# A change to a kernel

A Trainium2 kernel in Tile. Each change is traced through the code before it is run; then its result is given, and at the end why.

## The inputs

From the reference program:

~~~python
D_MODEL = 2048
BATCH = 1
SEQ = 256
DEPTH = 1
GRID_W = 64
CTX_LEN = 256
GLA_HEADS = 8
GLA_DK = 64
GLA_DV = 128
GLA_RANK = 16
GLA_TAU = 16.0
GLA_CHUNK = 64
DIFF_HEADS = 8
DIFF_DQK = 64
DIFF_DV = 128
D_FF = 5632
CONV_W = 3
Q_BLOCK = 128
ROPE_THETA = 10000.0
EPS = 1e-6
GLA_QK = GLA_HEADS * GLA_DK
GLA_V = GLA_HEADS * GLA_DV
DIFF_QK = DIFF_HEADS * 2 * DIFF_DQK
DIFF_V = DIFF_HEADS * DIFF_DV
IN_SIZES = [GLA_QK, GLA_QK, GLA_V, GLA_V, GLA_RANK, GLA_RANK, DIFF_QK, DIFF_QK, DIFF_V]
D_IN = sum(IN_SIZES)
IN_OFFSETS = [int(v) for v in np.cumsum(IN_SIZES)[:-1]]
kernel_name = "hybrid_gla_diffattn_convffn_dit_block"
~~~

The reference program's inputs, by name, type and shape:

~~~text
x: float32 [1, 256, 2048]
c: float32 [1, 2048]
ctx: float32 [1, 256, 2048]
c_ctx: float32 [2048]
w_ada: float32 [1, 2048, 12288]
b_ada: float32 [1, 12288]
norm1_w: float32 [1, 2048]
w_in: float32 [1, 2048, 6176]
w_a_up_f: float32 [1, 16, 512]
b_a_f: float32 [1, 512]
w_a_up_b: float32 [1, 16, 512]
b_a_b: float32 [1, 512]
gla_onorm_w: float32 [1, 128]
diff_qnorm_w: float32 [1, 64]
diff_knorm_w: float32 [1, 64]
lambda_q1: float32 [1, 64]
lambda_k1: float32 [1, 64]
lambda_q2: float32 [1, 64]
lambda_k2: float32 [1, 64]
diff_onorm_w: float32 [1, 128]
w_proj_gla: float32 [1, 1024, 2048]
w_proj_diff: float32 [1, 1024, 2048]
w_gate: float32 [1, 2048, 4096]
b_gate: float32 [1, 4096]
w_out: float32 [1, 2048, 2048]
norm2_w: float32 [1, 2048]
w_up: float32 [1, 2048, 11264]
conv_w: float32 [1, 3, 11264]
conv_b: float32 [1, 11264]
w_down: float32 [1, 5632, 2048]
~~~

## The kernel

This version passes the check below. Parts that the changes do not touch are left out, as marked.

~~~python
import math
from contextlib import ExitStack
import numpy as np
import concourse.bass as bass
import concourse.tile as tile
from concourse import mybir
F32 = mybir.dt.float32
F32R = mybir.dt.float32r
BF16 = mybir.dt.bfloat16
U8 = mybir.dt.uint8
AF = mybir.ActivationFunctionType
ALU = mybir.AluOpType
AX = mybir.AxisListType
PSUM = bass.MemoryType.PSUM
P = 128
D = 2048
T = 256
KT = D // P
HEADS = 8
DK = 64
DV = 128
RANK = 16
NPAIR = HEADS // 2
FF = 5632
FT = FF // P
GRID_W = 64
EPS = 1e-6
LAM_INIT = 0.8 - 0.6 * math.exp(-0.3 * 0)
GQ, GK, GV, GR, GA, DQ, DKO, DVO = 0, 512, 1024, 2048, 3072, 3104, 4128, 5152
LEVELS = [64, 32, 16, 8, 4, 2, 1]
C0 = 480
CR = (HEADS * DV - C0) // 2
NGK = 2
PSH = 4
PSH2 = 4
SCP = (0,1,3,6)
SWW = 32 + C0 + (NGK + 1) * P
UPS = 6
NRM = [(0, 0)] * 2 + [(j, j + 1) for j in range(12)] + [(12, 14), (14, 16)]
_VEC = {}
_o = 0
for _n, _w in [("b_ada", 96), ("norm1", 16), ("norm2", 16), ("ba", 8), ("gonorm", 1), ("qnorm", 1),
               ("knorm", 1), ("donorm", 1), ("b_gate", 32), ("lam", 256), ("conv_w", 3 * 2 * FT),
               ("conv_b", 2 * FT)]:
    _VEC[_n] = (_o, _w)
    _o += _w
NVEC = _o
NV1 = _VEC["lam"][0]
def _cols(w, cols):
    k = w.shape[0]
    return np.ascontiguousarray(w[:, cols].reshape(k // P, P, -1).transpose(1, 0, 2))
def _tiles(w, starts):
    k = w.shape[0]
    return np.ascontiguousarray(
        np.stack([w[:, s:s + P].reshape(k // P, P, P).transpose(1, 0, 2) for s in starts]))
def _vec_tiles(v):
    return v.reshape(-1, P).T
def _lay_out(i):
    a = {}
    x, ctx = np.asarray(i["x"])[0], np.asarray(i["ctx"])[0]
    w_ada = np.asarray(i["w_ada"])[0]
    w_in = np.asarray(i["w_in"])[0]
    both = np.concatenate([x.T, ctx.T], axis=1)
    a["xt"] = np.ascontiguousarray(both.reshape(KT, P, 2 * T).transpose(1, 0, 2))
    c2 = np.stack([np.asarray(i["c"])[0], np.asarray(i["c_ctx"])])
    a["crow"] = c2.reshape(1, 2 * D)
    a["ccol"] = np.ascontiguousarray(c2.reshape(2, KT, P).transpose(2, 1, 0))
    g1 = np.empty((2, KT // 2, P, 2 * D), w_ada.dtype)
    for q, g in np.ndindex(2, KT // 2):
        w = w_ada[:, q * D + 2 * g * P:q * D + 2 * (g + 1) * P]
        if q == 0 or g in SCP:
            g1[q, g] = w.reshape(KT, P, 2 * P).transpose(1, 0, 2).reshape(P, 2 * D)
        else:
            g1[q, g] = w.T.reshape(2, P, D).transpose(1, 0, 2).reshape(P, 2 * D)
    a["w_sh1"], a["w_sc1"] = g1
    a["w_ada"] = np.ascontiguousarray(w_ada[:, 2 * D:].T.reshape(64, P, D))
    sweep = list(range(GA, GA + 32)) + list(range(GV, GV + C0)) + list(range(GK, GK + NGK * P)) + list(range(DKO, DKO + P))
    a["w_sw"] = np.ascontiguousarray(w_in[:, sweep].reshape(KT, P, SWW))
    v1 = [w_in[:, GV + C0 + CR * j:GV + C0 + CR * (j + 1)] for j in range(2)]
    a["w_gv"] = np.ascontiguousarray(np.stack([w.reshape(8, 2, P, CR).transpose(0, 2, 1, 3) for w in v1]))
    v2 = [w_in[:, DVO + 512 * j:DVO + 512 * (j + 1)] for j in range(2)]
    a["w_dv"] = np.ascontiguousarray(np.stack([w.reshape(8, 2, P, 512).transpose(0, 2, 1, 3) for w in v2]))
    starts = ([GK + P * j for j in range(NGK, 4)] + [GQ + P * j for j in range(4)] + [DKO + P * j for j in range(1, 8)]
              + [DQ + P * j for j in range(8)] + [GR + P * j for j in range(8)])
    a["w_in"] = _tiles(w_in, starts)
    a["w_gate"] = _tiles(np.asarray(i["w_gate"])[0], range(0, 2 * D, P))
    pg, pd = np.asarray(i["w_proj_gla"])[0], np.asarray(i["w_proj_diff"])[0]
    a["w_proj"] = _tiles(np.concatenate([pg, pd], axis=0), range(0, D, P))
    a["w_out"] = _tiles(np.asarray(i["w_out"])[0], range(0, D, P))
    w_up = np.asarray(i["w_up"])[0]
    order = [s for j in range(FT) for s in (j * P, FF + j * P)]
    first = np.concatenate([w_up[:, s:s + P] for s in order[:UPS]], axis=1)
    a["w_up0"] = np.ascontiguousarray(first.reshape(KT, P, UPS * P))
    a["w_up"] = _tiles(w_up, order[UPS:])
    a["w_down"] = _tiles(np.asarray(i["w_down"])[0], range(0, D, P))
    wf, wb = np.asarray(i["w_a_up_f"])[0], np.asarray(i["w_a_up_b"])[0]
    wa = np.zeros((32, NPAIR, 2, P), wf.dtype)
    wa[:RANK, :, 0] = wf.reshape(RANK, NPAIR, P)
    wa[RANK:, :, 1] = wb.reshape(RANK, NPAIR, P)
    a["w_a"] = np.tile(wa, (3, 1, 1, 1))
    vec = {
        "b_ada": _vec_tiles(np.asarray(i["b_ada"])[0]),
        "norm1": _vec_tiles(np.asarray(i["norm1_w"])[0]),
# ... lines 104 to 106 left out
        "qnorm": np.tile(np.asarray(i["diff_qnorm_w"])[0], 2)[:, None],
        "knorm": np.tile(np.asarray(i["diff_knorm_w"])[0], 2)[:, None],
# ... lines 109 to 112 left out
        "lam": np.tile(np.concatenate([np.asarray(i[n])[0] for n in
# ... lines 114 to 122 left out
    sign = np.tile(np.repeat([-1.0, 1.0], 16), 2)[:, None]
    cos, sin = np.cos(ang), np.sin(ang) * sign
    rope = np.stack([np.tile(cos, (2, 1)), np.tile(sin, (2, 1))], axis=1)
# ... lines 126 to 133 left out
def layer_kernel(tc, I, out):
    nc = tc.nc
    V, S, G, PE = nc.vector, nc.scalar, nc.gpsimd, nc.tensor
    es = ExitStack()
    with es:
        cp = es.enter_context(tc.tile_pool(name="const", bufs=1))
        st = es.enter_context(tc.tile_pool(name="stream", bufs=1))
        hp = es.enter_context(tc.tile_pool(name="acts", bufs=1))
        ps = es.enter_context(tc.tile_pool(name="psum", bufs=1, space=PSUM))
        def acc_bank(name):
            return ps.tile([P, 512], F32, tag="acc", bufs=4, name=name)
        def aux_bank(name, j=0):
            return ps.tile([P, 512], F32, tag=f"aux{j}", bufs=2, name=name)
        ccol = cp.tile([P, KT, 2], F32, name="ccol")
        ident = cp.tile([P, P], F32, name="ident")
        bones = cp.tile([P, P], F32R, name="bones")
        ones = cp.tile([P, P], F32R, name="ones")
        vec = cp.tile([P, NVEC], F32, name="vec")
        rope = cp.tile([P, 2, T], F32, name="rope")
        masks = cp.tile([P, len(LEVELS), P], U8, name="masks")
        V.memset(ones.bitcast(F32), 1.0)
        epsb = cp.tile([P, 1], F32, name="epsb")
        V.memset(epsb, EPS)
        def vcol(name, j=0, n=1):
            o = _VEC[name][0] + j
            return vec[:, o:o + n]
        def after(later, earlier):
            tc.add_manual_dep(later.ins, earlier.ins.name,
                              mybir.DependencyInfo(mybir.DependencyClass.NoSync, mybir.DependencyReason.DATA),
                              reason="activation table order")
        def act_table(name, earlier):
            t = S.preload_act_table_set(name)
            for e in earlier:
                after(t, e)
            return t
# ... lines 169 to 171 left out
        def flush():
            while later:
                later.pop(0)()
        def split(raw, n):
            hi = st.tile([P, 512], F32R, tag="hi", bufs=4, name="whi")
            lo = st.tile([P, 512], F32R, tag="lo", bufs=4, name="wlo")
            copied[0] = S.copy(hi[:, :n], raw)
            splits[0] += 1
            e = G if splits[1] and splits[0] % splits[1] == 0 else V
            i = e.tensor_tensor(lo[:, :n], raw, hi[:, :n].bitcast(F32), op=ALU.subtract)
            if e is V:
                copied[1] = i
            return hi, lo
        def fetch(src, n):
            raw = st.tile([P, 1024], F32, tag="raw", bufs=4, name="wraw")
            nc.sync.dma_start(raw[:, :n], src)
            return raw
        def split_act(hi, lo, x):
            S.copy(hi, x)
            V.tensor_tensor(lo, x, hi.bitcast(F32), op=ALU.subtract)
        def col_tile(src, acts, b):
            nk = src.shape[1]
            for k0 in range(0, nk, 8):
# ... lines 195 to 198 left out
                for kk in range(kn):
# ... lines 200 to 203 left out
                    sl = slice(kk % 4 * P, (kk % 4 + 1) * P)
                    parts = [(b.rearrange("p (a b) -> p a b", a=2), whi, acts[k]), (b[:, T:], wlo, acts[k][:, 1, :])]
                    last = k == nk - 1
                    for o, w, act in parts[::-1] if last else parts:
                        PE.matmul(o, w[:, sl], act, start=k == 0 and w is whi, stop=last and w is whi)
        def added(dst, b):
            S.copy(dst, b[:, :T])
            V.tensor_tensor(dst, b[:, T:], dst, op=ALU.add)
        def row_tile(o, k, whi, wlo, sl, hi, lo, ts, first, last):
            PE.matmul(o, hi[k][:, ts], whi[:, sl], start=first, stop=False)
            PE.matmul(o, lo[k][:, ts], whi[:, sl], start=False, stop=False)
            PE.matmul(o, hi[k][:, ts], wlo[:, sl], start=False, stop=last)
        def newton_in(v, y, t, table=None):
            i = S.activation(y, v, AF.Ln)
            if table is not None:
                after(i, table)
            exps.append(S.activation(y, y, AF.Exp, scale=-0.5))
            V.tensor_tensor(t, v, y, op=ALU.mult)
            V.tensor_tensor(t, t, y, op=ALU.mult)
            V.scalar_tensor_tensor(y, t, -3.0, y, op0=ALU.add, op1=ALU.mult)
        def newton(pool, v, n, tag, table=None):
            y = pool.tile([P, n], F32, tag=tag + "y", name=tag + "y")
            t = pool.tile([P, n], F32, tag=tag + "t", name=tag + "t")
            newton_in(v[:, :n], y, t, table)
            return y
        exps = []
        A = [hp.tile([P, 2, T], F32R, name=f"A{k}") for k in range(KT)]
        B = [hp.tile([P, 2, T], F32R, tag=f"c{k}", name=f"B{k}") for k in range(KT)]
        C = []
        hl, hc = [([x[:, 1, :] for x in X], [x[:, 0, :] for x in X]) for X in (A, B)]
        def both_tile(b, k, whi, wlo, sl, first, last):
            for j, (hi, lo) in enumerate((hl, hc)):
                o = b[:, j * T:(j + 1) * T]
                PE.matmul(o, whi[:, sl], hi[k], start=first and j == 0, stop=False)
                PE.matmul(o, whi[:, sl], lo[k], start=False, stop=False)
                PE.matmul(o, wlo[:, sl], hi[k], start=False, stop=last and j == 1)
        cb = cp.tile([P, D], F32, name="cb")
        sweep = [acc_bank(f"sweep{j}") for j in range(4)] + [aux_bank(f"sweep{j}", 1 - j // 6) for j in range(4, 7)]
        with tc.tile_pool(name="first", bufs=1) as p1:
            def ada_slot():
                return p1.tile([P, 1024], F32, tag="ada", bufs=17, name="ada")
            rows = [st.tile([P, 1024], F32, tag="raw", bufs=4, name="row")[0:1, :] for _ in range(4)]
            nc.sync.dma_start(ccol, I["ccol"])
            cbc = p1.tile([P, D], F32, name="cbc")
            ccol_s = p1.tile([P, KT, 32], F32, name="ccol_s")
            sel = p1.tile([P, 2], F32, name="sel")
            ada = {}
            def load_ada(g):
                ada[g] = [ada_slot() for _ in range(8)]
                for q in range(8):
                    nc.sync.dma_start(ada[g][q], I["w_sh1" if q < 4 else "w_sc1"][g, :, q % 4 * 1024:(q % 4 + 1) * 1024])
            xt = [ada_slot().rearrange("p (a b) -> p a b", a=2) for _ in range(8)]
            for j in range(8):
                nc.sync.dma_start(xt[j], I["xt"][:, 2 * j:2 * j + 2, :])
            for q in range(4):
                nc.sync.dma_start(rows[q], I["crow"][:, q * 1024:(q + 1) * 1024])
            nc.sync.dma_start(ident, I["ident"])
            nc.sync.dma_start(vec[:, :NV1], I["vec"][:, :NV1])
            load_ada(0)
            for q in range(4):
                G.partition_broadcast((cb if q < 2 else cbc)[:, q % 2 * 1024:(q % 2 + 1) * 1024], rows[q])
            V.memset(ccol_s, 0.0)
            V.tensor_reduce(sel, ident.rearrange("p (a b) -> p b a", a=4)[:, :2, :], axis=AX.X, op=ALU.add)
            silus = [S.activation(ccol_s[:, :, :2], ccol, AF.Silu)]
            silus += [S.activation(t, t, AF.Silu) for t in (cb, cbc)]
            junk = p1.tile([P, 512], BF16, name="junk")
            sc_raw = p1.tile([P, KT, 2, 4], F32, name="sc_raw")
            b1 = p1.tile([P, KT], F32, name="b1")
            nw1 = p1.tile([P, KT], F32, name="nw1")
            quarters = [slice(q * 512, (q + 1) * 512) for q in range(4)]
            def ada_rows(w):
                ab = aux_bank("ab")
                for kk in range(KT):
                    j = 32 * (kk % 4)
                    PE.matmul(ab[j:j + 32, :T], ccol_s[:, kk, :], w[kk // 4][:, kk % 4 * T:(kk % 4 + 1) * T],
                              start=kk < 4, stop=kk >= KT - 4, tile_position=(0, j))
                row = p1.tile([P, T], F32, tag="row", bufs=1, name="row")
                S.copy(row, ab[:, :T])
                ab = aux_bank("abT")
                for u in range(2):
                    PE.matmul(ab[:, 2 * u:2 * u + 2], row[:, u * P:(u + 1) * P], sel, start=True, stop=True)
                return ab
            def shift(g):
                sh = p1.tile([P, 2, 2], F32, tag="sh", bufs=2, name="sh")
                ab = ada_rows(ada[g][:4])
                for u in range(2):
                    S.activation(sh[:, u], ab[:, 2 * u:2 * u + 2], AF.Identity, bias=vcol("b_ada", 2 * g + u))
                return sh
            def scale(g):
                sc = p1.tile([P, 2, 2], F32, tag="sc", bufs=2, name="sc")
                ab = ada_rows(ada[g][4:]) if g in SCP else None
                for u in range(2):
                    k = 2 * g + u
                    if g in SCP:
                        raw = ab[:, 2 * u:2 * u + 2]
                    else:
                        raw = sc[:, u]
                        for q in range(4):
                            w = ada[g][4 + 2 * u + q // 2][:, quarters[q % 2]]
                            V.tensor_tensor_reduce(junk, w, cb[:, quarters[q]], 1.0, 0.0, op0=ALU.mult,
                                                   op1=ALU.add, accum_out=sc_raw[:, k, 0, q:q + 1])
                            prod = p1.tile([P, 512], F32, tag="sq", bufs=3, name="prod")
                            G.tensor_tensor(prod, w, cbc[:, quarters[q]], op=ALU.mult)
                            S.activation(prod, prod, AF.Copy, accum_out=sc_raw[:, k, 1, q:q + 1])
                        V.tensor_reduce(raw, sc_raw[:, k], axis=AX.X, op=ALU.add)
                    V.tensor_scalar(sc[:, u], raw, b1[:, k:k + 1], nw1[:, k:k + 1], op0=ALU.add, op1=ALU.mult)
                return sc
            V.tensor_scalar(b1, vcol("b_ada", 16, 16), 1.0, None, op0=ALU.add)
            V.tensor_scalar(nw1, vcol("norm1", 0, 16), -0.5, None, op0=ALU.mult)
            ss = aux_bank("ss")
            sa = [p1.tile([P, 2 * T], F32, tag=t, name=f"sa_{t}") for t in ("n1y", "n1t")]
            for k in range(KT):
                xk = xt[k // 2][:, k % 2, :]
                if k < 2:
                    S.activation(sa[k], xk, AF.Square)
                    continue
                sq = p1.tile([P, 2 * T], F32, tag="sq", bufs=3, name="sq")
                if k % 4 == 3:
                    G.tensor_tensor(sq, xk, xk, op=ALU.mult)
                else:
                    S.activation(sq, xk, AF.Square)
                V.tensor_tensor(sa[k % 2], sa[k % 2], sq, op=ALU.add)
            V.tensor_tensor(sa[0], sa[0], sa[1], op=ALU.add)
            PE.matmul(ss, ones.bitcast(F32), sa[0], start=True, stop=True)
            v1 = p1.tile([P, 512], F32, tag="sq", bufs=3, name="v1")
            V.tensor_scalar(v1, ss, 1.0 / D, EPS, op0=ALU.mult, op1=ALU.add)
            z1 = newton(p1, v1, 512, "n1", act_table("natural_log_exp_and_others", silus))
            sh0, sc0 = shift(0), scale(0)
            def stage(g, sh, sc):
                for u in range(2):
                    k = 2 * g + u
                    xk = xt[g][:, u, :]
                    (V if k == 0 else G).tensor_tensor(xk, xk, z1, op=ALU.mult)
                    for j, (hi, lo) in enumerate((hl, hc)):
                        xj = xk[:, j * T:(j + 1) * T]
                        S.activation(xj, xj, AF.Identity, bias=sh[:, u, j:j + 1], scale=sc[:, u, j:j + 1])
                        split_act(hi[k], lo[k], xj)
            load_ada(1)
            stage(0, sh0, sc0)
            for k in range(KT):
                if k % 2 == 0 and k // 2 + 1 < KT // 2:
                    if k // 2 + 2 < KT // 2:
                        load_ada(k // 2 + 2)
                    stage(k // 2 + 1, shift(k // 2 + 1), scale(k // 2 + 1))
                raw = fetch(I["w_sw"][k], SWW)
                whi, wlo = split(raw[:, :32 + C0], 32 + C0)
                last = k == KT - 1
                for t in range(4):
                    hi, lo = (hl, hc)[t // 2]
                    row_tile(sweep[t][:, :32 + C0], k, whi, wlo, slice(0, 32 + C0), hi, lo,
                             slice((t % 2) * P, (t % 2 + 1) * P), k == 0, last)
                whi, wlo = split(raw[:, 32 + C0:SWW], SWW - 32 - C0)
                for g in range(3):
                    both_tile(sweep[4 + g], k, whi, wlo, slice(g * P, (g + 1) * P), k == 0, last)
        mraw = st.tile([P, 1024], F32, tag="raw", bufs=4, name="mraw")
        tc.keep_in_program_order(nc.sync.dma_start(mraw, I["masks"].rearrange("p a b -> p (a b)")))
        G.tensor_copy(masks.rearrange("p a b -> p (a b)"), mraw[:, :len(LEVELS) * P])
        G.tensor_copy(bones, mraw[:, len(LEVELS) * P:])
        tc.keep_in_program_order(nc.sync.dma_start(rope, I["rope"]))
        tc.keep_in_program_order(nc.sync.dma_start(vec[:, NV1:], I["vec"][:, NV1:]))
        r2 = es.enter_context(ExitStack())
        p2 = r2.enter_context(tc.tile_pool(name="mix", bufs=1))
        oy = [p2.tile([P, 2 * T + 4], F32, tag=f"oy{p}", name=f"oy{p}")[:, :2 * T] for p in range(NPAIR)]
        gr = [p2.tile([P, 2 * T + 4], F32, tag=f"gr{p}", name=f"gr{p}")[:, :2 * T] for p in range(NPAIR)]
        dk = [p2.tile([P, 2 * T + 4], F32, tag=f"dk{h}", name=f"dk{h}")[:, :2 * T] for h in range(HEADS)]
        def norm_tiles():
            return [tp.tile([P, 512], F32, tag=t, name=t) for t in ("nraw", "nsq", "hny", "hnt")]
        def sums(o, m, sq, halves=None):
            n = sq.shape[1]
            hi, lo = halves or split(sq, n)
            PE.matmul(o, m, hi[:, :n], start=True, stop=False)
            PE.matmul(o, m, lo[:, :n], start=False, stop=True)
        def heads_norm(b, wname, done, o, sq, y, t):
            n = o.shape[1]
            if n == T:
                added(o, b)
                S.activation(sq, o, AF.Square)
            else:
                S.activation(sq, b, AF.Square)
                S.copy(o, b)
            def rest():
                s = acc_bank("hss")
                sums(s[:, :n], bones, sq)
                V.tensor_scalar(sq, s[:, :n], 1.0 / DK, EPS, op0=ALU.mult, op1=ALU.add)
                newton_in(sq, y, t)
                V.scalar_tensor_tensor(o, o, wname, y, op0=ALU.mult, op1=ALU.mult)
                done(o)
            later.append(rest)
        def onormed(pool, dst, ob, w, halves=None):
            raw = pool.tile([P, T], F32, tag="oraw", name="oraw")
            sq = pool.tile([P, T], F32, tag="osq", name="osq")
# ... lines 395 to 402 left out
            v = pool.tile([P, T], F32, tag="osq", name="ov")
# ... lines 404 to 406 left out
        SHUF = [(j + 16) % 32 for j in range(32)]
        def roped(pool, dst, src, bufs=1):
            t = pool.tile([P, T], F32, tag="rt", bufs=bufs, name="rt")
            V.stream_shuffle(t, src, SHUF)
            G.tensor_tensor(t, t, rope[:, 1, :], op=ALU.mult)
            G.tensor_tensor(dst, src, rope[:, 0, :], op=ALU.mult)
            V.tensor_tensor(dst, dst, t, op=ALU.add)
        splits[1] = PSH
        nwt = cp.tile([P, 4], F32, name="nwt")
# ... lines 416 to 418 left out
        ada2 = cp.tile([P, 64, 2], F32, name="ada2")
        adav = cp.tile([P, 64], F32, name="adav")
        ada_at, ada_due, ada_raw, ada_pool = [0], [0.0], [], [st, 1]
        def ada_load():
            j, q = divmod(ada_at[0], 2)
            raw = ada_pool[0].tile([P, 1024], F32, tag="araw", bufs=ada_pool[1], name="araw")
            tc.keep_in_program_order(nc.sync.dma_start(raw, I["w_ada"][j, :, q * 1024:(q + 1) * 1024]))
            ada_raw.append((raw, j, q))
            ada_at[0] += 1
        def ada_dot():
            raw, j, q = ada_raw.pop(0)
            i = V.tensor_tensor_reduce(raw, raw, cb[:, q * 1024:(q + 1) * 1024], 1.0, 0.0, op0=ALU.mult,
                                       op1=ALU.add, accum_out=ada2[:, j, q:q + 1])
            if copied[1] is not None:
                after(i, copied[1])
        def ada_next(n):
            ada_due[0] += n
            while ada_at[0] < min(128, int(ada_due[0])):
                if len(ada_raw) == ada_pool[1]:
                    ada_dot()
                ada_load()
        def ada_buffers(pool, n):
            while ada_raw:
                ada_dot()
            ada_pool[:] = pool, n
        def ada_done(j0):
            assert ada_at[0] >= 2 * (j0 + 16)
            while ada_at[0] - len(ada_raw) < 2 * (j0 + 16):
                ada_dot()
            sl = slice(j0, j0 + 16)
            V.tensor_tensor(adav[:, sl], ada2[:, sl, 0], ada2[:, sl, 1], op=ALU.add)
            V.tensor_tensor(adav[:, sl], adav[:, sl], vcol("b_ada", 32 + j0, 16), op=ALU.add)
        tp = r2.enter_context(tc.tile_pool(name="ntmp", bufs=1))
        with tc.tile_pool(name="gla", bufs=1) as pg:
            gv = pg.tile([P, 4, HEADS * DV], F32, name="gv")
            gaT = pg.tile([96, 4 * P], F32R, name="gaT")
# ... lines 455 to 457 left out
            for t in range(4):
                g3 = pg.tile([P, 3, 32], F32, tag="g3", bufs=2, name="g3")
                V.tensor_copy(g3, sweep[t][:, :32].unsqueeze(1).to_broadcast([P, 3, 32]))
                PE.transpose(gb[:96, t * P:(t + 1) * P], g3.rearrange("p a b -> p (a b)"), ident)
                V.tensor_copy(gv[:, t, :C0], sweep[t][:, 32:32 + C0])
            for p in range(NGK):
                qk[p] = pg.tile([P, 3, T], F32, tag="qk", bufs=2, name="qk")
                S.copy(qk[p][:, 1:3, :].rearrange("p a b -> p (a b)"), sweep[4 + p])
            def dk_done(h, b):
                def keep(o):
                    S.copy(dk[h][:, T:], o[:, T:])
                    roped(tp, dk[h][:, :T], o[:, :T])
                heads_norm(b, nwt[:, 2:3], keep, *norm_tiles())
            dk_done(0, sweep[6])
            flush()
            S.copy(gaT, gb[:96, :])
            V.tensor_tensor(gaT[32:64], gb[32:64, :], gaT[32:64].bitcast(F32), op=ALU.subtract)
            def gv_chunk(j):
                banks = [acc_bank("gvb") for _ in range(4)]
                for q in range(8):
                    raw = fetch(I["w_gv"][j, q].rearrange("p a b -> p (a b)"), 2 * CR)
                    ada_next(0.5)
                    for a in range(2):
                        whi, wlo = split(raw[:, a * CR:(a + 1) * CR], CR)
                        k = 2 * q + a
                        for t in range(4):
                            hi, lo = (hl, hc)[t // 2]
                            row_tile(banks[t][:, :CR], k, whi, wlo, slice(0, CR), hi, lo,
                                     slice((t % 2) * P, (t % 2 + 1) * P), k == 0, k == KT - 1)
                o = C0 + CR * j
                for t in range(4):
                    S.copy(gv[:, t, o:o + CR], banks[t][:, :CR])
            def q_tile(p):
                ada_next(0.5)
                b = acc_bank("gq")
                col_tile(I["w_in"][4 - NGK + p], A, b)
                S.activation(qk[p][:, 0, :], b[:, :T], AF.Copy, scale=DK ** -0.5)
                V.scalar_tensor_tensor(qk[p][:, 0, :], b[:, T:], DK ** -0.5, qk[p][:, 0, :], op0=ALU.mult, op1=ALU.add)
            def k_tile(p):
                ada_next(1)
                qk[p] = pg.tile([P, 3, T], F32, tag="qk", bufs=2, name="qk")
                b = acc_bank("gk")
                col_tile2(I["w_in"][p - NGK], b)
                S.copy(qk[p][:, 1:3, :].rearrange("p a b -> p (a b)"), b)
            def col_tile2(src, b):
                for k0 in range(0, KT, 8):
                    if k0:
                        flush()
                    raw = fetch(src[:, k0:k0 + 8, :].rearrange("p a b -> p (a b)"), 1024)
                    for kk in range(8):
                        if kk % 4 == 0:
                            whi, wlo = split(raw[:, kk * P:(kk + 4) * P], 512)
                        k = k0 + kk
                        both_tile(b, k, whi, wlo, slice(kk % 4 * P, (kk % 4 + 1) * P), k == 0, k == KT - 1)
            def dk_tile(h):
                ada_next(1)
                b = acc_bank("dk")
                col_tile2(I["w_in"][7 - NGK + h], b)
                dk_done(h, b)
            def gr_tile(h):
                ada_next(1)
                b = acc_bank("gr")
                col_tile(I["w_in"][23 - NGK + h], A, b)
                added(gr[h // 2][:, h % 2 * T:(h % 2 + 1) * T], b)
            def gla_pair(p):
                q, kl, kc = qk[p][:, 0, :], qk[p][:, 1, :], qk[p][:, 2, :]
                bfb = pg.tile([P, 2, T], F32, tag="bfb", name="bfb")
                rc = pg.tile([P, 2, T], F32, tag="rc", name="rc")
                wr = pg.tile([96, 2, P], F32, tag="wr", name="wr")
                nc.sync.dma_start(wr, I["w_a"][:, p])
                wa = pg.tile([96, 2, P], F32R, tag="wa", name="wa")
                S.copy(wa, wr)
                V.tensor_tensor(wa[64:96], wr[64:96], wa[64:96].bitcast(F32), op=ALU.subtract)
                for d in range(2):
# ... lines 532 to 534 left out
                    l = pg.tile([P, 512], F32, tag="l", name="l")
                    m = pg.tile([P, 512], F32, tag="m", name="m")
# ... lines 537 to 558 left out
                kn = pg.tile([P, 512], F32, tag="l", name="kn").rearrange("p (a b c) -> p a b c", a=2, b=2)
# ... lines 560 to 568 left out
                state = pg.tile([P, 2, DV], F32, tag="state", name="state")
# ... lines 570 to 572 left out
                bl = pg.tile([P, 4], F32, tag="bl", name="bl")
                V.tensor_scalar(bl[:, 0:1], bfb[:, 0, P - 1:P], 1.0 / 16, None, op0=ALU.mult)
                V.tensor_scalar(bl[:, 1:2], bfb[:, 1, P:P + 1], 1.0 / 16, None, op0=ALU.mult)
                qe = pg.tile([P, 2, T], F32, tag="qe", name="qe")
# ... lines 577 to 581 left out
                at = pg.tile([P, 2, 2, T], F32, tag="at", name="at")
                def score(Q, K, off, take):
                    bs = [aux_bank("sc", j) for j in range(2)]
                    for c in range(2):
                        cq = 1 - c if off else c
                        for j in range(2):
                            PE.matmul(bs[j][:, c * P:(c + 1) * P], K[j * 64:(j + 1) * 64, c * P:(c + 1) * P],
                                      Q[j * 64:(j + 1) * 64, cq * P:(cq + 1) * P], start=True, stop=True)
                    for j in range(2):
                        v = at[:, j].rearrange("p c i -> p (c i)")
                        v = v[:, P:3 * P] if off else v.rearrange("p (a b) -> p a b", b=P)[:, 0:4:3, :]
                        take(v, bs[j][:, :T] if off else bs[j][:, :T].rearrange("p (a b) -> p a b", b=P))
                score(q, kl, False, lambda v, b: S.activation(v, b, AF.Copy, scale=2.0))
                e = pg.tile([P, 2, T], F32, tag="e", bufs=2, name="e")
# ... lines 596 to 601 left out
                for li, m in enumerate(LEVELS):
                    e = pg.tile([P, 2, T], F32, tag="e", bufs=2, name="e")
# ... lines 604 to 652 left out
        with tc.tile_pool(name="diff", bufs=1) as pd:
            dv = pd.tile([P, 4, HEADS * DV], F32, name="dv")
            dq = {}
            lam = pd.tile([P, 4], F32, name="lam")
            lt = pd.tile([P, 64], F32, name="lt")
            for j in range(2):
                V.tensor_tensor_reduce(lt, vcol("lam", 128 * j, 64), vcol("lam", 128 * j + 64, 64), 1.0, 0.0,
                                       op0=ALU.mult, op1=ALU.add, accum_out=lam[:, j:j + 1])
            exps.append(S.activation(lam[:, 0:2], lam[:, 0:2], AF.Exp))
            V.tensor_tensor(lam[:, 2:3], lam[:, 0:1], lam[:, 1:2], op=ALU.subtract)
            V.tensor_scalar(lam[:, 2:3], lam[:, 2:3], LAM_INIT, None, op0=ALU.add)
            def dv_chunk(j):
                banks = [acc_bank("dvb") for _ in range(4)]
                turn = [6, 7, 0, 1, 2, 3, 4, 5] if j else list(range(8))
                for q in turn:
                    if q == turn[1]:
                        flush()
                    raw = fetch(I["w_dv"][j, q].rearrange("p a b -> p (a b)"), 1024)
                    ada_next(1)
                    for a in range(2):
                        whi, wlo = split(raw[:, a * 512:(a + 1) * 512], 512)
                        k = 2 * q + a
                        for t in range(4):
                            hi, lo = (hl, hc)[t // 2]
                            row_tile(banks[t], k, whi, wlo, slice(0, 512), hi, lo, slice((t % 2) * P, (t % 2 + 1) * P),
                                     k == 2 * turn[0], k == 2 * turn[-1] + 1)
                for t in range(4):
                    S.copy(dv[:, t, 512 * j:512 * (j + 1)], banks[t])
            def dq_tile(h):
                ada_next(0.5)
                dq[h] = pd.tile([P, T], F32, tag="dq", bufs=5, name="dq")
                b = aux_bank("dq") if h < 2 else acc_bank("dq")
                col_tile(I["w_in"][15 - NGK + h], A, b)
                heads_norm(b, nwt[:, 1:2], lambda o: roped(pd, dq[h], o, 1),
                           *[t[:, h % 2 * T:(h % 2 + 1) * T] for t in nts])
            qs, ks = {}, {}
            def halves(h):
                qs[h] = pd.tile([P, 2, T], F32R, tag="qs", bufs=2, name="qs")
                split_act(qs[h][:, 0, :], qs[h][:, 1, :], dq[h])
                ks[h] = [hp.tile([P, 512], F32R, tag=f"c{KT - 4 + 2 * (h % 2) + j}", name="ks") for j in range(2)]
                split_act(*ks[h], dk[h])
            pms, pTs = {}, {}
            def scores(h, c):
                pm = []
                bs = [aux_bank("s", m) for m in range(2)]
                for i, j in ((0, 0), (1, 0), (0, 1)):
                    for m in range(2):
                        r = slice(m * 64, (m + 1) * 64)
                        PE.matmul(bs[m], qs[h][r, i, c * P:(c + 1) * P], ks[h][j][r, :], start=i + j == 0, stop=j == 1)
                sm = pd.tile([P, 4], F32, tag="sm", bufs=3, name="sm")
                for m in range(2):
                    V.tensor_reduce(sm[:, m:m + 1], bs[m], axis=AX.X, op=ALU.max)
                    V.tensor_scalar(sm[:, m:m + 1], sm[:, m:m + 1], -(DK ** -0.5), None, op0=ALU.mult)
                    e = pd.tile([P, 512], F32, tag=f"p{m}", bufs=2, name="pe")
# ... lines 707 to 711 left out
            def attend(h, c):
                pm, sm = pms.pop((h, c))
                if c == 0:
                    pTs[h] = pd.tile([P, 4, T], F32, tag="pT", bufs=2, name="pT")
# ... lines 716 to 726 left out
                o = pd.tile([P, T], F32, tag="ob", name="ob")
                osq = pd.tile([P, 2, T], F32R, tag="osqs", name="osqs")
                onormed(pd, o, ob, nwt[:, 3:4], [osq[:, j, :] for j in range(2)])
                yb[h] = p2.tile([P, 2 * T + 4], F32R, tag=f"dk{h}", name=f"yb{h}")[:, :2 * T]
                split_act(yb[h][:, T:], yb[h][:, :T], o)
            gates, ya, yb = {}, {}, {}
            def gate_tile(j):
                ada_next(1)
                b = acc_bank("gate")
                col_tile(I["w_gate"][j], A, b)
                if j == len(C):
                    C.append(hp.tile([P, 2, T], F32, tag=f"c{j}", name=f"C{j}"))
                gates[j] = C[j % KT][:, j // KT, :]
                S.activation(gates[j], b[:, :T], AF.Identity, bias=vcol("b_gate", j))
                V.tensor_tensor(gates[j], b[:, T:], gates[j], op=ALU.add)
# ... lines 742 to 764 left out
        p3 = r2.enter_context(tc.tile_pool(name="merge", bufs=1))
# ... lines 766 to 768 left out
        for p in range(NPAIR):
            e = p3.tile([P, 512], F32, tag="ge", name="ge")
# ... lines 771 to 774 left out
            for j, tag in enumerate((f"oy{p}", f"gr{p}")):
                h = 2 * p + j
                ya[h] = p2.tile([P, 2 * T + 4], F32R, tag=tag, name=f"ya{h}")[:, :2 * T]
                split_act(ya[h][:, T:], ya[h][:, :T], e[:, j * T:(j + 1) * T])
        yap, ybp = [[y[h].rearrange("p (a b) -> p a b", a=2) for h in range(HEADS)] for y in (ya, yb)]
        for c in range(KT):
# ... lines 781 to 787 left out
            for b, j in ((ba, c), (bb, 16 + c)):
                t = p3.tile([P, T], F32, tag="pt", bufs=2, name="pt")
# ... lines 790 to 797 left out
        slots = [f"oy{p}" for p in range(NPAIR)] + [f"gr{p}" for p in range(NPAIR)] + [f"dk{h}" for h in range(HEADS)]
        a2 = cp.tile([P, KT], F32, name="a2")
        def unnormed(k):
            t = p3.tile([P, T + 2], F32, tag="un", bufs=2, name="un")
            V.tensor_scalar(t[:, :T], x1[k], a2[:, k:k + 1], None, op0=ALU.mult)
            G.tensor_copy(t[:, T:], adav[:, 16 + k:17 + k].to_broadcast([P, 2]))
            r = p2.tile([P, 2 * T + 4], F32R, tag=slots[k], name=f"raw{k}")
            raws.append((r[:, :T + 2], r[:, T + 2:]))
            split_act(*raws[k], t)
        half = KT // 2
        for c in range(KT):
# ... lines 809 to 818 left out
            xr = p3.tile([P, T], F32, tag="xr", bufs=2, name="xr")
# ... lines 820 to 826 left out
            sq = p3.tile([P, T], F32, tag="sq2" if c else "sq_sum", bufs=2 if c else 1, name="sq2")
# ... lines 828 to 832 left out
        def norm2():
            ss2 = aux_bank("ss2")
            PE.matmul(ss2[:, :T], ones.bitcast(F32), sq_sum, start=True, stop=False)
            PE.matmul(ss2[:, :T], ones.bitcast(F32), sq, start=False, stop=True)
            v2 = p3.tile([P, T], F32, name="v2")
            V.tensor_scalar(v2, ss2[:, :T], 1.0 / D, EPS, op0=ALU.mult, op1=ALU.add)
            return newton(p3, v2, T, "n2", act_table("natural_log_exp_and_others", sigs))
        def normed(k):
            t = p3.tile([P, T], F32, tag="h2t", bufs=2, name="h2t")
            G.tensor_tensor(t, x1[k], z2, op=ALU.mult)
            b2 = adav[:, 16 + k:17 + k]
            S.activation(A[k][:, 1, :], t, AF.Identity, bias=b2, scale=a2[:, k:k + 1])
            V.tensor_scalar(t, t, a2[:, k:k + 1], b2, op0=ALU.mult, op1=ALU.add)
            V.tensor_tensor(A[k][:, 0, :], t, A[k][:, 1, :].bitcast(F32), op=ALU.subtract)
# ... lines 847 to 870 left out
        with tc.tile_pool(name="ffn", bufs=1) as pf:
# ... lines 872 to 874 left out
            def temp():
                temps[0] += 1
                return C[temps[0] % (KT - UPS)][:, 1, :]
            def conv(b, ct):
                u = temp()
                S.activation(u, b, AF.Identity, bias=vcol("conv_b", ct), scale=vcol("conv_w", 2 * FT + ct))
                V.scalar_tensor_tensor(u[:, 1:], b[:, :T - 1], vcol("conv_w", ct), u[:, 1:],
                                       op0=ALU.mult, op1=ALU.add)
                V.scalar_tensor_tensor(u[:, :T - 1], b[:, 1:], vcol("conv_w", 4 * FT + ct), u[:, :T - 1],
                                       op0=ALU.mult, op1=ALU.add)
                return u
            def gated(j, bg, bv):
                ug = conv(bg, j)
                uv = conv(bv, FT + j)
                after(S.activation(ug, ug, AF.Silu), silu)
                V.tensor_tensor(ug, ug, uv, op=ALU.mult)
                g = pf.tile([P, 2, T], F32R, name=f"g{j}")
                split_act(g[:, 1, :], g[:, 0, :], ug)
                gs.append(g)
# ... lines 894 to 912 left out
def kernel(**inputs):
# ... lines 914 to 917 left out
    I = {n: nc.dram_tensor(f"in_{n}", a.shape, mybir.dt.from_np(a.dtype), kind="ExternalInput").ap()
         for n, a in arrays.items()}
    out = nc.dram_tensor("out_yt", (D, T), F32, kind="ExternalOutput").ap()
# ... lines 921 to 926 left out
~~~

## The check

Each version is built for the chip and then run in the instruction-level simulator with its race detector on. The run must end, and the outputs must be finite and agree with the reference within bounds. A version can fail by a data race, a semaphore race, a deadlock, NaN or inf, wrong values, a read of memory that it has not written, or a refusal by the build. The simulator fills memory that was never written with NaN and refuses most reads of bytes that still belong to an earlier tile. Tile gives a tile its slot at its first write; tiles of one tag take their slots in the order in which the code first writes them, while other ready work may be reordered; a deadlock over slots is found when the kernel is built. The race detector takes semaphore waits and drains, with what follows from them, as order. Queue order serves between TensorE's matmuls and transposes, except in the row-tile case below; on another engine it does not order a compute instruction's write after an earlier compute instruction's read, whatever the distance. It also counts as data races, when nothing orders them, two engines on one PSUM bank and 32-partition quadrant, reads included; two matmuls from different row tiles of one tiling mode into one bank and quadrant; and two Pool instructions in which different Q7 cores both read or both write the same 16 partitions, the cores being counted from each operand's start partition. A wait on an engine's compute instruction covers its earlier compute instructions. Most reads of SBUF or PSUM bytes last written under another tensor's name are refused, padding included.

## Change 1, to the kernel above

~~~diff
--- before.py
+++ after.py
@@ -33,9 +33,9 @@
 NGK = 2
 PSH = 4
 PSH2 = 4
-SCP = (0,1,3,6)
 SWW = 32 + C0 + (NGK + 1) * P
 UPS = 6
+SLOTS = 20
 NRM = [(0, 0)] * 2 + [(j, j + 1) for j in range(12)] + [(12, 14), (14, 16)]
 _VEC = {}
 _o = 0
@@ -63,15 +63,11 @@
     both = np.concatenate([x.T, ctx.T], axis=1)
     a["xt"] = np.ascontiguousarray(both.reshape(KT, P, 2 * T).transpose(1, 0, 2))
     c2 = np.stack([np.asarray(i["c"])[0], np.asarray(i["c_ctx"])])
-    a["crow"] = c2.reshape(1, 2 * D)
     a["ccol"] = np.ascontiguousarray(c2.reshape(2, KT, P).transpose(2, 1, 0))
     g1 = np.empty((2, KT // 2, P, 2 * D), w_ada.dtype)
     for q, g in np.ndindex(2, KT // 2):
         w = w_ada[:, q * D + 2 * g * P:q * D + 2 * (g + 1) * P]
-        if q == 0 or g in SCP:
-            g1[q, g] = w.reshape(KT, P, 2 * P).transpose(1, 0, 2).reshape(P, 2 * D)
-        else:
-            g1[q, g] = w.T.reshape(2, P, D).transpose(1, 0, 2).reshape(P, 2 * D)
+        g1[q, g] = w.reshape(KT, P, 2 * P).transpose(1, 0, 2).reshape(P, 2 * D)
     a["w_sh1"], a["w_sc1"] = g1
     a["w_ada"] = np.ascontiguousarray(w_ada[:, 2 * D:].T.reshape(64, P, D))
     sweep = list(range(GA, GA + 32)) + list(range(GV, GV + C0)) + list(range(GK, GK + NGK * P)) + list(range(DKO, DKO + P))
@@ -227,12 +223,12 @@
             newton_in(v[:, :n], y, t, table)
             return y
         exps = []
-        A = [hp.tile([P, 2, T], F32R, name=f"A{k}") for k in range(KT)]
-        B = [hp.tile([P, 2, T], F32R, tag=f"c{k}", name=f"B{k}") for k in range(KT)]
-        C = []
-        hl, hc = [([x[:, 1, :] for x in X], [x[:, 0, :] for x in X]) for X in (A, B)]
+        A, B, C = [], [], []
+        (hl, ll), (hc, lc) = H = ([], []), ([], [])
+        def spare(k, j, name):
+            return hp.tile([P, 512], F32, tag=f"{'ac'[j]}{k}", name=name)
         def both_tile(b, k, whi, wlo, sl, first, last):
-            for j, (hi, lo) in enumerate((hl, hc)):
+            for j, (hi, lo) in enumerate(H):
                 o = b[:, j * T:(j + 1) * T]
                 PE.matmul(o, whi[:, sl], hi[k], start=first and j == 0, stop=False)
                 PE.matmul(o, whi[:, sl], lo[k], start=False, stop=False)
@@ -241,120 +237,139 @@
         sweep = [acc_bank(f"sweep{j}") for j in range(4)] + [aux_bank(f"sweep{j}", 1 - j // 6) for j in range(4, 7)]
         with tc.tile_pool(name="first", bufs=1) as p1:
             def ada_slot():
-                return p1.tile([P, 1024], F32, tag="ada", bufs=17, name="ada")
-            rows = [st.tile([P, 1024], F32, tag="raw", bufs=4, name="row")[0:1, :] for _ in range(4)]
-            nc.sync.dma_start(ccol, I["ccol"])
-            cbc = p1.tile([P, D], F32, name="cbc")
+                return p1.tile([P, 1024], F32, tag="ada", bufs=SLOTS, name="ada")
             ccol_s = p1.tile([P, KT, 32], F32, name="ccol_s")
             sel = p1.tile([P, 2], F32, name="sel")
+            nc.sync.dma_start(ccol, I["ccol"])
+            nc.sync.dma_start(ident, I["ident"])
+            xt = []
+            for j in range(12):
+                if j < 8:
+                    xt.append(spare(8 + j // 2, j % 2, "x"))
+                    nc.sync.dma_start(xt[-1], I["xt"][:, j, :])
+                else:
+                    x = ada_slot().rearrange("p (a b) -> p a b", a=2)
+                    nc.sync.dma_start(x, I["xt"][:, 2 * j - 8:2 * j - 6, :])
+                    xt += [x[:, 0, :], x[:, 1, :]]
+                if j == 0:
+                    nc.sync.dma_start(vec[:, :NV1], I["vec"][:, :NV1])
             ada = {}
             def load_ada(g):
-                ada[g] = [ada_slot() for _ in range(8)]
+                ada[g] = [ada_slot() for q in range(8)]
                 for q in range(8):
                     nc.sync.dma_start(ada[g][q], I["w_sh1" if q < 4 else "w_sc1"][g, :, q % 4 * 1024:(q % 4 + 1) * 1024])
-            xt = [ada_slot().rearrange("p (a b) -> p a b", a=2) for _ in range(8)]
-            for j in range(8):
-                nc.sync.dma_start(xt[j], I["xt"][:, 2 * j:2 * j + 2, :])
-            for q in range(4):
-                nc.sync.dma_start(rows[q], I["crow"][:, q * 1024:(q + 1) * 1024])
-            nc.sync.dma_start(ident, I["ident"])
-            nc.sync.dma_start(vec[:, :NV1], I["vec"][:, :NV1])
             load_ada(0)
-            for q in range(4):
-                G.partition_broadcast((cb if q < 2 else cbc)[:, q % 2 * 1024:(q % 2 + 1) * 1024], rows[q])
             V.memset(ccol_s, 0.0)
             V.tensor_reduce(sel, ident.rearrange("p (a b) -> p b a", a=4)[:, :2, :], axis=AX.X, op=ALU.add)
             silus = [S.activation(ccol_s[:, :, :2], ccol, AF.Silu)]
-            silus += [S.activation(t, t, AF.Silu) for t in (cb, cbc)]
-            junk = p1.tile([P, 512], BF16, name="junk")
-            sc_raw = p1.tile([P, KT, 2, 4], F32, name="sc_raw")
+            logs = act_table("natural_log_exp_and_others", silus)
+            for q in range(4):
+                b = acc_bank("cbb")
+                for u in range(4):
+                    PE.matmul(b[:, u * P:(u + 1) * P], ccol_s[:, 4 * q + u, 0:1].to_broadcast([P, P]), ident,
+                              start=True, stop=True)
+                V.tensor_copy(cb[:, q * 512:(q + 1) * 512], b)
             b1 = p1.tile([P, KT], F32, name="b1")
             nw1 = p1.tile([P, KT], F32, name="nw1")
-            quarters = [slice(q * 512, (q + 1) * 512) for q in range(4)]
             def ada_rows(w):
                 ab = aux_bank("ab")
                 for kk in range(KT):
                     j = 32 * (kk % 4)
                     PE.matmul(ab[j:j + 32, :T], ccol_s[:, kk, :], w[kk // 4][:, kk % 4 * T:(kk % 4 + 1) * T],
                               start=kk < 4, stop=kk >= KT - 4, tile_position=(0, j))
-                row = p1.tile([P, T], F32, tag="row", bufs=1, name="row")
+                row = p1.tile([P, T], F32, tag="row", bufs=2, name="row")
                 S.copy(row, ab[:, :T])
+                return row
+            def ada_cols(row):
                 ab = aux_bank("abT")
                 for u in range(2):
                     PE.matmul(ab[:, 2 * u:2 * u + 2], row[:, u * P:(u + 1) * P], sel, start=True, stop=True)
                 return ab
-            def shift(g):
+            def shift(g, row):
                 sh = p1.tile([P, 2, 2], F32, tag="sh", bufs=2, name="sh")
-                ab = ada_rows(ada[g][:4])
+                ab = ada_cols(row)
                 for u in range(2):
-                    S.activation(sh[:, u], ab[:, 2 * u:2 * u + 2], AF.Identity, bias=vcol("b_ada", 2 * g + u))
+                    V.tensor_scalar(sh[:, u], ab[:, 2 * u:2 * u + 2], vcol("b_ada", 2 * g + u), None, op0=ALU.add)
                 return sh
-            def scale(g):
+            def scale(g, row):
                 sc = p1.tile([P, 2, 2], F32, tag="sc", bufs=2, name="sc")
-                ab = ada_rows(ada[g][4:]) if g in SCP else None
+                ab = ada_cols(row)
                 for u in range(2):
                     k = 2 * g + u
-                    if g in SCP:
-                        raw = ab[:, 2 * u:2 * u + 2]
-                    else:
-                        raw = sc[:, u]
-                        for q in range(4):
-                            w = ada[g][4 + 2 * u + q // 2][:, quarters[q % 2]]
-                            V.tensor_tensor_reduce(junk, w, cb[:, quarters[q]], 1.0, 0.0, op0=ALU.mult,
-                                                   op1=ALU.add, accum_out=sc_raw[:, k, 0, q:q + 1])
-                            prod = p1.tile([P, 512], F32, tag="sq", bufs=3, name="prod")
-                            G.tensor_tensor(prod, w, cbc[:, quarters[q]], op=ALU.mult)
-                            S.activation(prod, prod, AF.Copy, accum_out=sc_raw[:, k, 1, q:q + 1])
-                        V.tensor_reduce(raw, sc_raw[:, k], axis=AX.X, op=ALU.add)
-                    V.tensor_scalar(sc[:, u], raw, b1[:, k:k + 1], nw1[:, k:k + 1], op0=ALU.add, op1=ALU.mult)
+                    V.tensor_scalar(sc[:, u], ab[:, 2 * u:2 * u + 2], b1[:, k:k + 1], nw1[:, k:k + 1],
+                                    op0=ALU.add, op1=ALU.mult)
                 return sc
-            V.tensor_scalar(b1, vcol("b_ada", 16, 16), 1.0, None, op0=ALU.add)
-            V.tensor_scalar(nw1, vcol("norm1", 0, 16), -0.5, None, op0=ALU.mult)
-            ss = aux_bank("ss")
-            sa = [p1.tile([P, 2 * T], F32, tag=t, name=f"sa_{t}") for t in ("n1y", "n1t")]
+            sa = [spare(j, 0, "sa") for j in range(2)]
             for k in range(KT):
-                xk = xt[k // 2][:, k % 2, :]
+                xk = xt[k]
                 if k < 2:
                     S.activation(sa[k], xk, AF.Square)
                     continue
-                sq = p1.tile([P, 2 * T], F32, tag="sq", bufs=3, name="sq")
-                if k % 4 == 3:
+                sq = spare(k // 2, k % 2, "sq") if k < 8 else spare(k // 2 - 4, k % 2, "sq") if k > 9 else spare(k - 8, 1, "sq")
+                if k % 4 == 3 and k < KT - 1:
                     G.tensor_tensor(sq, xk, xk, op=ALU.mult)
                 else:
                     S.activation(sq, xk, AF.Square)
                 V.tensor_tensor(sa[k % 2], sa[k % 2], sq, op=ALU.add)
+            V.tensor_scalar(b1, vcol("b_ada", 16, 16), 1.0, None, op0=ALU.add)
+            V.tensor_scalar(nw1, vcol("norm1", 0, 16), -0.5, None, op0=ALU.mult)
+            ss = aux_bank("ss")
             V.tensor_tensor(sa[0], sa[0], sa[1], op=ALU.add)
             PE.matmul(ss, ones.bitcast(F32), sa[0], start=True, stop=True)
-            v1 = p1.tile([P, 512], F32, tag="sq", bufs=3, name="v1")
+            v1 = p1.tile([P, 512], F32, name="v1")
             V.tensor_scalar(v1, ss, 1.0 / D, EPS, op0=ALU.mult, op1=ALU.add)
-            z1 = newton(p1, v1, 512, "n1", act_table("natural_log_exp_and_others", silus))
-            sh0, sc0 = shift(0), scale(0)
+            z1 = p1.tile([P, 512], F32, name="z1")
+            newton_in(v1, z1, spare(12, 0, "zt"), logs)
+            sh0 = shift(0, ada_rows(ada[0][:4]))
+            sc0 = scale(0, ada_rows(ada[0][4:]))
             def stage(g, sh, sc):
                 for u in range(2):
                     k = 2 * g + u
-                    xk = xt[g][:, u, :]
-                    (V if k == 0 else G).tensor_tensor(xk, xk, z1, op=ALU.mult)
-                    for j, (hi, lo) in enumerate((hl, hc)):
+                    xk = xt[k]
+                    for X, Y, (hi, lo) in zip((A, B), "ac", H):
+                        X.append(hp.tile([P, 2, T], F32R, tag=f"{Y}{k}", name=f"{Y}{k}"))
+                        hi.append(X[k][:, 1, :])
+                        lo.append(X[k][:, 0, :])
+                    for j, (hi, lo) in enumerate(H):
                         xj = xk[:, j * T:(j + 1) * T]
-                        S.activation(xj, xj, AF.Identity, bias=sh[:, u, j:j + 1], scale=sc[:, u, j:j + 1])
-                        split_act(hi[k], lo[k], xj)
+                        V.scalar_tensor_tensor(xj, xj, sc[:, u, j:j + 1], z1[:, j * T:(j + 1) * T],
+                                               op0=ALU.mult, op1=ALU.mult)
+                        S.activation(hi[k], xj, AF.Identity, bias=sh[:, u, j:j + 1])
+                        V.scalar_tensor_tensor(lo[k], xj, sh[:, u, j:j + 1], hi[k].bitcast(F32),
+                                               op0=ALU.add, op1=ALU.subtract)
             load_ada(1)
             stage(0, sh0, sc0)
-            for k in range(KT):
-                if k % 2 == 0 and k // 2 + 1 < KT // 2:
-                    if k // 2 + 2 < KT // 2:
-                        load_ada(k // 2 + 2)
-                    stage(k // 2 + 1, shift(k // 2 + 1), scale(k // 2 + 1))
-                raw = fetch(I["w_sw"][k], SWW)
-                whi, wlo = split(raw[:, :32 + C0], 32 + C0)
-                last = k == KT - 1
+            raws1 = {}
+            def sweep_split(k):
+                raws1[k] = raw = fetch(I["w_sw"][k], SWW)
+                return split(raw[:, :32 + C0], 32 + C0), split(raw[:, 32 + C0:SWW], SWW - 32 - C0)
+            def sweep_rows(k, whi, wlo):
                 for t in range(4):
-                    hi, lo = (hl, hc)[t // 2]
+                    hi, lo = H[t // 2]
                     row_tile(sweep[t][:, :32 + C0], k, whi, wlo, slice(0, 32 + C0), hi, lo,
-                             slice((t % 2) * P, (t % 2 + 1) * P), k == 0, last)
-                whi, wlo = split(raw[:, 32 + C0:SWW], SWW - 32 - C0)
+                             slice((t % 2) * P, (t % 2 + 1) * P), k == 0, k == KT - 1)
+            def sweep_cols(k, whi, wlo):
                 for g in range(3):
-                    both_tile(sweep[4 + g], k, whi, wlo, slice(g * P, (g + 1) * P), k == 0, last)
+                    both_tile(sweep[4 + g], k, whi, wlo, slice(g * P, (g + 1) * P), k == 0, k == KT - 1)
+            for g in range(KT // 2):
+                more = g + 1 < KT // 2
+                k = 2 * g
+                if more:
+                    row = ada_rows(ada[g + 1][:4])
+                first, second = sweep_split(k)
+                sweep_rows(k, *first)
+                if more:
+                    sh = shift(g + 1, row)
+                    row = ada_rows(ada[g + 1][4:])
+                sweep_cols(k, *second)
+                if more:
+                    sc = scale(g + 1, row)
+                    if g + 2 < KT // 2:
+                        load_ada(g + 2)
+                    stage(g + 1, sh, sc)
+                first, second = sweep_split(k + 1)
+                sweep_rows(k + 1, *first)
+                sweep_cols(k + 1, *second)
         mraw = st.tile([P, 1024], F32, tag="raw", bufs=4, name="mraw")
         tc.keep_in_program_order(nc.sync.dma_start(mraw, I["masks"].rearrange("p a b -> p (a b)")))
         G.tensor_copy(masks.rearrange("p a b -> p (a b)"), mraw[:, :len(LEVELS) * P])
@@ -481,7 +496,7 @@
                         whi, wlo = split(raw[:, a * CR:(a + 1) * CR], CR)
                         k = 2 * q + a
                         for t in range(4):
-                            hi, lo = (hl, hc)[t // 2]
+                            hi, lo = H[t // 2]
                             row_tile(banks[t][:, :CR], k, whi, wlo, slice(0, CR), hi, lo,
                                      slice((t % 2) * P, (t % 2 + 1) * P), k == 0, k == KT - 1)
                 o = C0 + CR * j
@@ -673,7 +688,7 @@
                         whi, wlo = split(raw[:, a * 512:(a + 1) * 512], 512)
                         k = 2 * q + a
                         for t in range(4):
-                            hi, lo = (hl, hc)[t // 2]
+                            hi, lo = H[t // 2]
                             row_tile(banks[t], k, whi, wlo, slice(0, 512), hi, lo, slice((t % 2) * P, (t % 2 + 1) * P),
                                      k == 2 * turn[0], k == 2 * turn[-1] + 1)
                 for t in range(4):
~~~

### Trace

1. Hunks in diff order.
 - Constants: `SCP` goes, `SLOTS = 20` comes.
 - `_lay_out`: `crow` goes; every `g1[q, g]` now takes the k-major layout.
 - Setup: A, B, C start empty; `H` holds the hi/lo lists; `spare(k, j, name)` makes [P, 512] F32 tiles in pool `hp` under tags `a{k}` and `c{k}`.
 - First phase: `ada` slots rise from 17 to 20; eight x tiles move to `a8`..`c11`, eight stay in four `ada` slots; `cb` now comes from PE through `cbb` acc banks.
 - `ada_rows` is split from `ada_cols`; shift and scale run on V.
 - Sum of squares: `sa`, `sq` and newton's t become spares; v1 and z1 become own tiles of p1.
 - `stage` allocates A[k] and B[k] and does the affine in three instructions.
 - The sweep loop is reordered.
 - `gv_chunk` and `dv_chunk` read `H[t // 2]`.

2. Does anything still need the removed names? `SCP`, `crow`, `rows`, `cbc`, `junk`, `sc_raw` and `quarters` are used only in removed lines among those printed. `hl, hc` stay bound by `(hl, ll), (hc, lc) = H = ...`. Hence no dangling name in the printed code; parts of `_lay_out` and `kernel` are left out.

3. Layout. With all g k-major, `ada_rows(ada[g][4:])` reads `w[kk // 4][:, kk % 4 * T:...]`: 4 tiles of 1024 columns, 16 blocks of 256. kk = 0 is tile 0 at column 0, kk = 7 is tile 1 at 768, kk = 15 is tile 3 at 768. This matches the reshape to (P, 2D).

4. Space in p1, per partition. Growth: 3 × 4096 for `ada`, 1024 for the second `row`, 4096 for v1 and z1. Removed: cbc 8192, three `sq` 6144, n1y and n1t 4096, junk 1024, sc_raw 512. That is 17408 against 19968, a shrink. In `hp` each spare is 512 × 4 = 2048 bytes, equal to [P, 2, T]. Space holds.

5. `cb` through PE: `PE.matmul(b[:, u * P:(u + 1) * P], ccol_s[:, 4 * q + u, 0:1].to_broadcast([P, P]), ident, ...)`. The output at [m, n] is the sum over p of c[p]·ident[p, n] = c[n], for K-tile 4q + u. For q = 0, u = 0 this fills columns 0..127; for q = 3, u = 3 it is K-tile 15 and columns 1920..2047. Column 0 of `ccol_s` is `c`, already through Silu. Both operands are F32 in SBUF and the output is one bank. Each of the four groups is one matmul on its own columns, so clearing the bits of the bank harms none, as the Trainium skill's PSUM page states for groups with nothing left to accumulate.

6. Do the four `cbb` tiles conflict with `sweep[0..3]`, made earlier from the same four `acc` slots? The sweep tiles are first written in `sweep_rows(0, ...)`, after the `cbb` tiles are copied by V. A slot goes to a tile at first write, so they follow one another.

7. aux0, two slots. Write order: ss, ab, abT, ab, abT for group 0; then ab (g=1), abT, ab, `sweep[6]` in `sweep_cols(0)`, abT, then ab and abT with one slot for each next group. Each ab is released by `S.copy(row, ...)` before its abT, each abT by the V reads before the next ab. `row` has two slots. No cycle here.

8. `ada` slots: 4 of x, 8 of group 0, 8 of group 1 = 20. `load_ada(2)` needs group 0 freed, which `ada_rows(ada[0]...)` does before. `load_ada(3)` comes after both reads of group 1's successors in the order of the code: at g = 1 both reads of ada[2] precede it. No wait on something later.

9. x tiles: xt[0..7] sit in a8, c8, ..., a11, c11. A[8] is first written in `stage(4)`, after xt[0..7] were last read by stages 0 to 3. This one is ordered by the slot release.

10. Now the spares of the sum of squares, each tag having one slot since `hp` has `bufs=1` and `spare` gives no `bufs`.
 - `sa = [spare(j, 0, "sa") for j in range(2)]`: sa[0] is tag a0, sa[1] is tag a1.
 - k = 0: ACT writes sa[0], which takes a0. k = 1: ACT writes sa[1], which takes a1.
 - k = 2: k < 8, so `spare(k // 2, k % 2, "sq")` is spare(1, 0), tag `a1`.
 Is sa[1] finished by then? It is not: it is updated at k = 3, 5, ..., 15 by `V.tensor_tensor(sa[k % 2], sa[k % 2], sq, op=ALU.add)`, and last read in `V.tensor_tensor(sa[0], sa[0], sa[1], op=ALU.add)`.

11. Following the k = 2 square: its write by `S.activation(sq, xk, AF.Square)` is the first write of a new tile on a1. The slot comes free only with the release of sa[1], which depends on all accessors of sa[1]. The last accessor is the final add. That add reads sa[0], which must include the k = 2 update `V.tensor_tensor(sa[0], sa[0], sq)`. That update reads the k = 2 sq, which has no slot. So sq(2) → release of sa[1] → final add → sa[0] at k = 2 → sq(2): a closed cycle. Reordering of ready work cannot open it, since every edge is a data or slot dependency.

12. Could the tags differ after all? `f"{'ac'[j]}{k}"` with j = 0, k = 1 is "a1" in both calls. k = 10 gives spare(5 - 4, 0), again a1, so it meets the same holder. The others: k = 3 is c1, 4..7 are a2, c2, a3, c3, k = 8 is c0, k = 9 is c1 after k = 3's use, 11 is c1, 12..15 are a2..c3; each is free by then. Only k = 2 and k = 10 collide with the live sa[1].

13. The remaining places, briefly. `zt` on a12 is freed before A[12]. In `stage`, xj = x·sc·z1 with sc holding the −0.5 factor, then hi = xj + sh rounded, lo = (xj + sh) − hi: the same algebra as before. `scalar=sh[:, u, j:j + 1]` is an F32 [P, 1] in SBUF, legal on V. The `H[t // 2]` pairs are hi and lo lists with 16 entries by then.

14. Weighing. The cycle on tag a1 is certain on every schedule and is met while the slots are handed out, before any simulation, so no value or race fault can come first. No operand or space refusal was found. The forecast is a deadlock over the slot of `a1`, found when the kernel is built.

Verdict before the run: it deadlocks (chance of passing: 3 in 100).

### Result

The version deadlocked.

~~~text
DeadlockException: Deadlock detected!
Tile sq_167 (needed by I-168, InstActivation from kernel.py::312) is waiting for a slot of tag 'a1' of pool 'acts' (bufs=1); all of that tag's slots are held by sa_164.
Tile ada_395 (needed by I-403, InstDMACopy from kernel.py::260) is waiting for a slot of tag 'ada' (without tag= or offset=, a tile's tag is its name) of pool 'first' (bufs=20); all of that tag's slots are held by ada_109, ada_111, ada_113, ada_115, ada_117, ada_118, ada_119, ada_120, ada_121, ada_122, ada_123, ada_124, ada_273, ada_274, ada_275, ada_276, ada_277, ada_278, ada_279, ada_280.
Tile sq_197 (needed by I-198, InstActivation from kernel.py::312) is waiting for a slot of tag 'a2' of pool 'acts' (bufs=1); all of that tag's slots are held by sq_173.
Tile sq_203 (needed by I-204, InstActivation from kernel.py::312) is waiting for a slot of tag 'a3' of pool 'acts' (bufs=1); all of that tag's slots are held by sq_179.
Tile whi_488 (needed by I-490, InstTensorCopy from kernel.py::174) is waiting for a slot of tag 'hi' of pool 'stream' (bufs=4); all of that tag's slots are held by whi_326, whi_330, whi_429, whi_433.
Tile wraw_810 (needed by I-811, InstDMACopy from kernel.py::183) is waiting for a slot of tag 'raw' of pool 'stream' (bufs=4); all of that tag's slots are held by wraw_486, wraw_589, wraw_648, wraw_751.
If the tiles on a line above must be live at the same time, raise bufs= for their tag or give some of them another tag.
  line 936, in kernel: with tile.TileContext(nc, schedule_with_timeline_sim=True) as tc:
~~~

## Trying a fix

Steps 10 to 12 found this fault. `sq_167` is the k = 2 square, and `sa_164`, which holds `a1`, is sa[1]. A repair must move sa[1] off every tag of the squares; moving `sa` mends k = 10 too, while moving only one square would not.

~~~diff
--- before.py
+++ after.py
@@ -300,5 +300,5 @@
                                     op0=ALU.add, op1=ALU.mult)
                 return sc
-            sa = [spare(j, 0, "sa") for j in range(2)]
+            sa = [spare(4 + j, 0, "sa") for j in range(2)]
             for k in range(KT):
                 xk = xt[k]
~~~

The squares use a1, a2, a3 and c0 to c3, x uses a8 to c11, and `zt` uses a12, so a4 and a5 serve `sa` alone until A[4] and A[5] in stage(2), after the final add and the `ss` matmul. Tile sizes are unchanged; only tag a4 and a5 gain an early user. The other waits in the message follow from the stalled sum. The remaining risk is a second fault in the reordered sweep or the broadcast matmul that the build stop hid. Chance of passing: 84 in 100.

The patched version passed the check.

The pass confirms that separating `sa[1]` from the squares opens the cycle, and that no second fault lay behind it for the check; the patched version was not run on a chip. "A repair must move sa[1] off every tag of the squares" is too strong: moving both squares, k = 2 and k = 10, off `a1` would serve too. The patch cures the fault for the check and gives up no part of the change.

## Why change 1 failed

The rule is that a tag with one slot gives it to a new tile only after every accessor of the old tile is done. It applies here because `hp` has `bufs=1` and `spare` gives no `bufs`; the deadlock message shows the k = 2 square waiting for `a1` while sa[1] holds it. In the kernel before the change, the two sums had tags `n1y` and `n1t` and the squares had `sq` with `bufs=3`, so no square ever asked for the slot of a live sum.

On a chip. The build stops while the instructions are being ordered, so no program exists and nothing reaches a chip.

The trace in hindsight. The forecast was right, and by the real cause. Step 10 found the shared tag, step 11 the cycle; step 12's list of tags for k = 3 to 15 recounts correctly, as do the 17408 and 19968 bytes of step 4 and the 20 slots of step 8.

Step 7 gives the order of first writes on aux0 rightly. The loop calls `row = ada_rows(ada[g + 1][4:])` before `sweep_cols(k, *second)`, so the order is ab, abT, ab, `sweep[6]`, abT. Its finding of no cycle stands as well: `S.copy(row, ab[:, :T])` frees that second ab.

The pass of the patched version settles the doubts on `cbb`, aux0, `ada` and space as far as the check goes. Steps 2 and 13 covered printed lines only.

To carry over. When scratch tiles move onto computed tags of a pool with `bufs=1`, list the tag for every loop index and compare it with the tags of accumulators that stay live through the whole loop.
